# A change to a kernel

A Trainium2 kernel in raw Bass. Each change is traced through the code before it is run; then its result is given, and at the end why.

## The inputs

From the reference program:

~~~python
D_MODEL = 1024
BATCH = 1
SEQ = 512
DEPTH = 1
EPS = 1e-6
A_HEAD_DIM = 64
A_HEADS_PER_GROUP = 4
A_GROUPS = ((128, 1), (512, 4), (2048, 16))
A_HEADS = A_HEADS_PER_GROUP * len(A_GROUPS)
A_WIDTH = A_HEADS * A_HEAD_DIM
A_OUT = A_HEADS_PER_GROUP * A_HEAD_DIM
A_ROT_DIM = A_HEAD_DIM // 4
A_ROPE_THETA = 500000.0
B_HEADS = 8
B_NOPE = 64
B_ROPE = 32
B_QK = B_NOPE + B_ROPE
B_V = 64
B_Q_RANK = 512
B_KV_RANK = 256
B_ROPE_THETA = 10000.0
B_BLOCK = 128
B_OUT = B_HEADS * B_V
D_FF = 4 * D_MODEL
IN_A = 3 * A_WIDTH
IN_B = B_Q_RANK + B_KV_RANK + B_ROPE
IN_G = 2 * D_MODEL
IN_TOTAL = IN_A + IN_B + IN_G
CHUNK = 64
Q_BLOCK = 128
NEG_BIG = -1e30
EXP_CLIP = 60.0
D_MIX = D_MODEL
N_MIXERS = 4
GROUP_W = D_MIX // N_MIXERS
S5_CH = 16
S5_GROUPS = GROUP_W // S5_CH
S5_STATE = 64
S5_DT_MIN = 1e-3
S5_DT_MAX = 1e-1
HG_HEADS = 4
HG_DH = GROUP_W // HG_HEADS
FOX_HEADS = 4
FOX_DH = GROUP_W // FOX_HEADS
ML_HEADS = 4
ML_DH = GROUP_W // ML_HEADS
ML_CONV = 4
F32 = jnp.float32
def setup_inputs(seed=0):
    out = dict(first_inputs(seed))
    for name, value in second_inputs(seed + 1).items():
        if name != "x":
            out[name + "_2"] = value
    return out
def setup_inputs(seed=0):
    import zlib
    import numpy as np
    out = dict(_drawn_inputs(seed))
    spreads = {}
    factors = {'b_gate': 7.981,
     's5_lambda_re_2': 64.0,
     's5_c_re_2': 2.726,
     'mix_gain_2': 5.301,
     'ln_mix_pre_2': 3.481,
     'ln_mix_post_2': 4.694,
     'ln_ffn_pre_2': 4.369,
     'ln_ffn_post_2': 22.994,
     's5_b_re_2': 2.791,
     's5_b_im_2': 2.947,
     's5_c_im_2': 5.696}
    for name, (base, spread) in spreads.items():
        noise = np.random.default_rng([zlib.crc32(name.encode()), seed]).standard_normal(out[name].shape)
        drawn = base * np.exp(spread * noise) if base else spread * noise
        out[name] = jnp.asarray(drawn.astype(out[name].dtype))
    for name, factor in factors.items():
        out[name] = (out[name] * factor).astype(out[name].dtype)
    return out
~~~

## The kernel

This version passes the check below. Parts that the changes do not touch are left out, as marked.

~~~python
from contextlib import ExitStack
import numpy as np
import concourse.bass as bass
from concourse import mybir
ALU = mybir.AluOpType
ACT = mybir.ActivationFunctionType
AX = mybir.AxisListType
F32 = mybir.dt.float32
BF16 = mybir.dt.bfloat16
F32R = mybir.dt.float32r
P = 128
S = 512
T = S // P
# ... lines 14 to 17 left out
DH = 64
# ... lines 19 to 43 left out
        self.sem = sem
        self.base = 0
class Kernel:
    pass
class Split:
    def __init__(self, hi, lo):
        self.hi, self.lo = hi, lo
    def __getitem__(self, at):
        return Split(self.hi[at], self.lo[at])
def plain(x):
    return x.bitcast(F32)
def allocate(nc, ctx, d):
# ... lines 56 to 79 left out
    k.pb = [ctx.enter_context(nc.psum_tensor(f"bank{i}", [P, 512], F32)) for i in range(8)]
# ... lines 81 to 97 left out
class Piece:
    def __init__(self, src, at=0, per=1, row=0):
        self.src, self.at, self.per, self.row = src, at, per, row
# ... lines 101 to 107 left out
    before = k.chunks[g - SLOTS].landed if g >= SLOTS else 0
    k.chunks.append(Weights(pieces, before))
def columns_of(d, name, chunks, per, width, a, b, beside=None):
    out = []
    for i, c in enumerate(chunks):
        src = d[name][c].rearrange("p (k w) -> p k w", k=per)[:, :, a:b]
        out.append(Piece(src, i * per * (b - a), per) if beside is None else Piece(src, beside * (b - a), per, 2 * (b - a)))
# ... lines 115 to 118 left out
def issue_chunks(k, eng, upto):
    upto = min(upto, len(k.chunks))
    for g in range(k.issued, upto):
# ... lines 122 to 124 left out
        for p in k.chunks[g].pieces:
            if p.row:
                dst = k.raw[:, g % SLOTS, 0:p.per * p.row].rearrange("p (k w) -> p k w", k=p.per)
                dst = dst[:, :, p.at:p.at + p.src.shape[2]]
            elif p.per > 1:
                n = p.per * p.src.shape[2]
                dst = k.raw[:, g % SLOTS, p.at:p.at + n].rearrange("p (k w) -> p k w", k=p.per)
# ... lines 132 to 135 left out
def split_hi(k, act, upto):
    upto = min(upto, len(k.chunks))
    for g in range(k.hi_next, upto):
# ... lines 139 to 143 left out
        k.nc.scalar.copy(k.ring.hi[:, g % SLOTS, 0:n], k.raw[:, g % SLOTS, 0:n]).then_inc(k.w_hi.sem, 1)
    k.hi_next = max(k.hi_next, upto)
def split_lo(k, dve, upto):
    upto = min(upto, len(k.chunks))
    for g in range(k.lo_next, upto):
        n = k.chunks[g].n
        dve.wait_ge(k.w_hi.sem, g + 1)
        k.nc.vector.tensor_tensor(k.ring.lo[:, g % SLOTS, 0:n], k.raw[:, g % SLOTS, 0:n],
                                  plain(k.ring.hi[:, g % SLOTS, 0:n]), ALU.subtract).then_inc(k.w_split.sem, 1)
# ... lines 153 to 157 left out
def products(k, out, pairs, first, last):
    n = 0
    for a, b in pairs:
        for x, y in ((a.hi, b.hi), (a.hi, b.lo), (a.lo, b.hi)):
            mm = k.nc.tensor.matmul(out, x, y, start=first and n == 0, stop=last and n == 3 * len(pairs) - 1)
            n += 1
    return mm
# ... lines 165 to 182 left out
class Opening:
    def __init__(self, k, at):
        self.k = k
        self.gain = k.sb("op_gain", at[0], [P, D])
        self.xn = k.sb("op_xn", at[1], [P, 2, D])
        self.junk = k.sb("op_junk", at[2], [P, D])
# ... lines 189 to 208 left out
    def turn(self, pe, t):
        k = self.k
        if t >= 2:
            pe.wait_ge(self.low.sem, self.low.base + 2 * (t - 2) + 2)
        pe.wait_ge(self.scaled.sem, self.scaled.base + t + 1)
        for f in range(KD):
            mm = k.nc.tensor.transpose(self.banks(t)[f // 4][:, f % 4 * P:f % 4 * P + P],
                                       self.xn[:, t % 2, f * P:(f + 1) * P], k.ident[:, :])
            if f % 4 == 3:
                mm.then_inc(self.turned.sem, 1)
    def pe(self, pe, t):
        k = self.k
        if t == 0:
            pe.wait_ge(self.cols_in.sem, 16)
            pe.wait_ge(self.ident_in.sem, 16)
            for f in range(KD):
                mm = k.nc.tensor.transpose(k.pb[f // 4][:, f % 4 * P:f % 4 * P + P],
                                           col(k, "mix_pre", f).to_broadcast([P, P]), k.ident[:, :])
                if f % 4 == 3:
                    mm.then_inc(self.spread.sem, 1)
            self.turn(pe, 0)
        if t + 1 < T:
            self.turn(pe, t + 1)
        if t == 0:
            pe.wait_ge(self.gained.sem, 2)
        pe.wait_ge(self.low.sem, self.low.base + 2 * t + 2)
    def act(self, act):
# ... lines 236 to 238 left out
        def square(t):
# ... lines 240 to 242 left out
            nc.scalar.activation(self.junk[:, :], k.h[:, t, :], ACT.Square, scale=1.0 / 32,
                                 accum_out=self.ms[:, t:t + 1]).then_inc(self.sumsq.sem, 1)
        def high_part(t):
            for c in range(2):
                act.wait_ge(self.turned.sem, self.turned.base + 2 * t + c + 1)
                nc.scalar.copy(k.xT.hi[:, 4 * c:4 * c + 4, t * P:(t + 1) * P],
# ... lines 249 to 267 left out
    def dve(self, dve):
# ... lines 269 to 272 left out
        def scale(t):
# ... lines 274 to 278 left out
        def low_part(t):
            for c in range(2):
                dve.wait_ge(self.high.sem, self.high.base + 2 * t + c + 1)
                v.tensor_tensor(k.xT.lo[:, 4 * c:4 * c + 4, t * P:(t + 1) * P],
                                self.banks(t)[c][:, :].rearrange("p (f e) -> p f e", f=4),
                                plain(k.xT.hi[:, 4 * c:4 * c + 4, t * P:(t + 1) * P]),
# ... lines 285 to 288 left out
        scale(0)
        mean(1)
        scale(1)
        mean(2)
        low_part(0)
        scale(2)
# ... lines 295 to 297 left out
        scale(3)
# ... lines 299 to 306 left out
def stage_norm_T(k, tag, src, width, gain, dst, xn_kb, arrive=None, sync=None):
# ... lines 308 to 313 left out
    with nc.Block() as block:
# ... lines 315 to 319 left out
        def _(act):
# ... lines 321 to 325 left out
            for f in range(kt):
                act.wait_ge(turned.sem, turned.base + f + 1)
                nc.scalar.mul(dst.hi[:, f, :], k.pb[f % 4][:, :], col(k, gain, f)).then_inc(ev_act.sem, 1)
# ... lines 329 to 333 left out
        def _(dve):
# ... lines 335 to 341 left out
            for f in range(kt):
                dve.wait_ge(ev_act.sem, ev_act.base + f + 1)
                nc.vector.scalar_tensor_tensor(out=dst.lo[:, f, :], in0=k.pb[f % 4][:, :], scalar=col(k, gain, f),
                                               in1=plain(dst.hi[:, f, :]), op0=ALU.mult,
# ... lines 346 to 373 left out
def stage_gemm(k, steps, evac, owner=None, act_each=None, dve_each=None, dve_tail=None, pool=None,
# ... lines 375 to 393 left out
    with nc.Block() as block:
# ... lines 395 to 403 left out
        def _(pe):
            seen = set()
            for i, (g, j, out, pairs, first, last) in enumerate(steps):
# ... lines 407 to 417 left out
                mm = products(k, out, pairs, first, last)
                if last:
                    mm.then_inc(done.sem, 1)
                elif i in marks:
                    mm.then_inc(k.w_used.sem, 1)
# ... lines 423 to 474 left out
    free_act.base, free_dve.base = a, v
# ... lines 476 to 481 left out
class Beside:
# ... lines 483 to 494 left out
    def pe(self, pe, r):
        for u in self.span(r, len(self.units)):
            i, half = self.units[u]
            g, j, out, pairs, _, _ = self.steps[i]
            wait_chunk(self.k, pe, g)
            if half == 0 and j >= 2:
                pe.wait_ge(self.free.sem, self.free.base + j - 1)
            n = len(pairs) // 2
            mm = products(self.k, out, pairs[half * n:half * n + n], half == 0, half == 1)
            if half:
                mm.then_inc(self.done.sem, 1)
# ... lines 506 to 513 left out
            act.wait_ge(self.done.sem, self.done.base + j + 1)
            self.evac(act, j, out).then_inc(self.free.sem, 1)
            if i % 2:
                split_hi(self.k, act, min(self.steps[i][0] + 1 + LEAD, self.end + LEAD))
    def dve(self, dve, r):
        if r == 0:
            split_lo(self.k, dve, self.first + LEAD)
            return
        for i in self.tiles(r - 1):
            if i % 2:
                split_lo(self.k, dve, min(self.steps[i][0] + 1 + LEAD, self.end + LEAD))
# ... lines 525 to 531 stand in the diff
        k.sig(n) for n in ("att_scored", "att_negmax", "att_exp", "att_turned", "att_ptT_act", "att_ptT_dve",
                           "att_mixed", "att_out"))
    k.att_n += 1
    probs = k.sb(f"probs{k.att_n}", bufs_kb, [P, 2, 512])
    probsT = k.sb(f"probsT{k.att_n}", bufs_kb + 4, [P, 2, 512])
    ns = max(len(b["segs"]) for b in batches)
    mx = k.sb(f"mx{k.att_n}", bufs_kb + 8, [P, nb, ns])
    nm = k.sb(f"nm{k.att_n}", bufs_kb + 8.5, [P, nb, ns])
    ls = k.sb(f"ls{k.att_n}", bufs_kb + 9, [P, nb, ns])
    li = k.sb(f"li{k.att_n}", bufs_kb + 9.5, [P, nb, ns])
    chain = k.sig("dve_chain")
# ... lines 543 to 548 stand in the diff
            if beside is not None:
                beside.sync(sp)
        @block.tensor
        def _(pe):
            def scores(i):
                b = batches[i]
                if i >= 2:
                    pe.wait_ge(expd.sem, expd.base + i - 1)
                for (c0, c1), parts in zip(b["segs"], b["scores"]):
                    for m, (a, r, lo, hi, *row) in enumerate(parts):
                        at = dict(tile_position=(row[0], 0)) if row else {}
# ... lines 560 to 565 stand in the diff
                if i >= 2:
                    ev = (ev_act, ev_dve)[i % 2]
                    pe.wait_ge(ev.sem, ev.base + i // 2)
                for c in range(0, width(b), P):
                    mm = nc.tensor.transpose(k.pb[2 + i % 2][:, c:c + P], probs[:, i % 2, c:c + P], k.ident[:, :])
                mm.then_inc(turned.sem, 1)
            def mix(i):
                b = batches[i]
                ev = (ev_act, ev_dve)[i % 2]
                pe.wait_ge(ev.sem, ev.base + i // 2 + 1)
                if i >= 2:
                    pe.wait_ge(out_free.sem, out_free.base + i - 1)
                for n, ((c0, c1), vs) in enumerate(zip(b["segs"], b["values"])):
                    for m, v in enumerate(vs):
                        mm = nc.tensor.matmul(k.pb[4 + i % 2][:, n * DH:(n + 1) * DH],
# ... lines 581 to 587 stand in the diff
                        beside.pe(pe, i)
                if 1 <= i <= nb:
                    turn(i - 1)
                if i >= 2:
                    mix(i - 2)
        def evac(who, eng, i):
            w = width(batches[i])
            eng.wait_ge(turned.sem, turned.base + i + 1)
            if i >= 2:
                eng.wait_ge(mixed.sem, mixed.base + i - 1)
            copy_out(k, who, probsT[:, i % 2, 0:w], k.pb[2 + i % 2][:, 0:w]).then_inc(
                (ev_act if who == "act" else ev_dve).sem, 1)
        @block.scalar
        def _(act):
            for i in range(nb + 1):
                if i < nb:
                    b = batches[i]
                    act.wait_ge(negmax.sem, negmax.base + i + 1)
# ... lines 606 to 612 stand in the diff
                if i >= 1 and (i - 1) % 2 == 0:
                    evac("act", act, i - 1)
                if beside is not None:
                    beside.act(act, i)
            if lse is not None:
                act.wait_ge(expd.sem, expd.base + nb)
                nc.scalar.activation(mx[:, :, :], ls[:, :, :], ACT.Ln).then_inc(chain_act.sem, 1)
        @block.vector
        def _(dve):
            link = Chain(dve, chain)
            if lse is not None:
                link(nc.vector.memset(ls[:, :, :], 1.0))
            for i in range(nb + 2):
                if i < nb:
                    b = batches[i]
                    m = len(b["segs"])
# ... lines 629 to 635 stand in the diff
                    evac("dve", dve, i - 1)
                if beside is not None and i <= nb:
                    beside.dve(dve, i)
                if i >= 2:
                    j = i - 2
                    b = batches[j]
                    m = len(b["segs"])
                    dve.wait_ge(expd.sem, expd.base + j + 1)
                    link(nc.vector.reciprocal(li[:, j, 0:m], ls[:, j, 0:m]))
                    dve.wait_ge(mixed.sem, mixed.base + j + 1)
                    if m == 1:
                        nc.vector.tensor_scalar(b["out"], k.pb[4 + j % 2][:, 0:DH], li[:, j, 0:1], None,
                                                ALU.mult).then_inc(out_free.sem, 1)
                    else:
                        nc.vector.tensor_tensor(
                            b["out"], k.pb[4 + j % 2][:, 0:m * DH].rearrange("p (m e) -> p m e", m=m),
                            li[:, j, 0:m].unsqueeze(2).to_broadcast([P, m, DH]), ALU.mult).then_inc(out_free.sem, 1)
            if lse is not None:
                dve.wait_ge(chain_act.sem, chain_act.base + 1)
                for dst, i, n in lse:
                    nc.vector.tensor_tensor(dst, mx[:, i, 0:n], nm[:, i, 0:n], ALU.subtract)
                chain_act.base += 1
    for s in (scored, negmax, expd, turned, mixed, out_free):
        s.base += nb
    ev_act.base += (nb + 1) // 2
    ev_dve.base += nb // 2
    if beside is not None:
        beside.close()
def turned_as(bank, m, form=0):
    if form < 0:
        return bank[0:m, 0:-form * T].rearrange("p (t e) -> p t e", t=T)
    return bank[0:m, :].rearrange("p (a c) -> p c a", c=form) if form else bank[0:m, :]
def stage_turn(k, items, before=None, sync=None):
# ... lines 669 to 678 left out
    with nc.Block() as block:
# ... lines 680 to 684 left out
        def _(dve):
            if before is not None:
                before(dve).then_inc(fed.sem, 1)
            for j, (_, m, dst, gain, *form) in enumerate(items):
                src = turned_as(k.pb[j % 4], m, *form)
                if isinstance(dst, Split):
                    dve.wait_ge(ev_act.sem, a0 + j + 1)
                    nc.vector.scalar_tensor_tensor(out=dst.lo, in0=src, scalar=1.0 if gain is None else gain,
                                                   in1=plain(dst.hi), op0=ALU.mult,
# ... lines 694 to 698 left out
        def _(act):
            for j, (_, m, dst, gain, *form) in enumerate(items):
                src = turned_as(k.pb[j % 4], m, *form)
                if isinstance(dst, Split):
                    act.wait_ge(turned.sem, turned.base + j + 1)
                    nc.scalar.mul(dst.hi, src, 1.0 if gain is None else gain).then_inc(ev_act.sem, 1)
# ... lines 705 to 720 left out
    ev_act.base, ev_dve.base = a, v
# ... lines 722 to 730 left out
class Closing:
    def __init__(self, k, tag, g, lhs, phases, gain_name, at, pre=None, part=None, needs=None, out=None, aside=None):
# ... lines 733 to 736 left out
        self.gain = k.sb(f"cl_gain_{tag}", at[0], [P, D])
        self.z = k.sb(f"cl_z_{tag}", at[1], [P, D])
        self.junk = k.sb(f"cl_junk_{tag}", at[2], [P, D])
        if pre is not None:
            self.gain2 = k.sb(f"cl_gain2_{tag}", at[3], [P, D])
            self.xn = k.sb(f"cl_xn_{tag}", at[4], [P, 2, D])
# ... lines 743 to 747 left out
    def bank(self, t, c):
        return self.k.pb[4 * c + t]
# ... lines 750 to 761 left out
    def sync(self, sp, after=None):
# ... lines 763 to 782 left out
    def pe(self, pe, held=None):
        k, nc = self.k, self.k.nc
        def product(p, t, c, start, stop):
            g = self.first + 2 * p + c
            return products(k, self.bank(t, c)[:, :], [(self.lhs(f, t), slot(k, g, i * 512, i * 512 + 512))
                                                       for i, f in enumerate(self.phases[p])], start, stop)
        def turn(t):
            for f in range(KD):
                if f % 4 == 0:
                    pe.wait_ge(self.xs.sem, self.xs.base + 2 * t + f // 4 + 1)
                mm = nc.tensor.transpose(self.bank(t, f // 4)[:, f % 4 * P:f % 4 * P + P],
                                         self.xn[:, t % 2, f * P:(f + 1) * P], k.ident[:, :])
                if f % 4 == 3:
                    mm.then_inc(self.turned.sem, 1)
        last = len(self.phases) - 1
        for p in range(last):
            for c in range(2):
                wait_chunk(k, pe, self.first + 2 * p + c)
                if (p, c) in self.needs:
                    pe.wait_ge(*self.needs[p, c])
                for t in range(T):
                    if p == 0 and held:
                        pe.wait_ge(*held[4 * c + t])
                    mm = product(p, t, c, p == 0, False)
                mm.then_inc(k.w_used.sem, 1)
        for c in range(2):
            wait_chunk(k, pe, self.first + 2 * last + c)
        if (last, 0) in self.needs:
            pe.wait_ge(*self.needs[last, 0])
        for t in range(T):
            for c in range(2):
                product(last, t, c, last == 0, True).then_inc(self.done.sem, 1)
                if self.pre is not None and t >= 2 and c == 0:
                    turn(t - 2)
        if self.pre is not None:
            turn(2)
            if self.aside is not None:
                pe.wait_ge(self.low.sem, self.low.base + 2)
                self.aside.turn(pe, self.bank(0, 0))
            turn(3)
    def square_y(self, act, t, c):
        nc, x = self.k.nc, 2 * t + c
        if self.part is None:
# ... lines 826 to 829 left out
            src = self.bank(t, c)[:, :]
# ... lines 831 to 836 left out
        nc.scalar.activation(self.junk[:, self.cols(c)], src, ACT.Square, scale=1.0 / 32,
                             accum_out=self.ms[:, x:x + 1]).then_inc(self.sq_y.sem, 1)
    def square_h(self, act, t):
        for c in range(2):
# ... lines 841 to 843 left out
            self.k.nc.scalar.activation(self.junk[:, self.cols(c)], self.k.h[:, t, self.cols(c)], ACT.Square, scale=1.0 / 32,
                                        accum_out=self.ms[:, x:x + 1]).then_inc(self.sq_h.sem, 1)
    def high_part(self, act, t):
        for c in range(2):
            act.wait_ge(self.turned.sem, self.turned.base + 2 * t + c + 1)
            self.k.nc.scalar.copy(self.k.xT.hi[:, 4 * c:4 * c + 4, t * P:(t + 1) * P],
                                  self.bank(t, c)[:, :].rearrange("p (f e) -> p f e", f=4)).then_inc(self.high.sem, 1)
# ... lines 851 to 855 left out
    def act(self, act):
# ... lines 857 to 873 left out
        if norm:
            self.high_part(act, 3)
            if self.aside is not None:
                self.aside.keep(act, self.bank(0, 0))
# ... lines 878 to 893 left out
    def dve(self, dve):
# ... lines 895 to 897 left out
        def take(t, c):
            x = 2 * t + c
            if self.part is None:
# ... lines 901 to 906 left out
                v.tensor_tensor(self.z[:, self.cols(c)], self.bank(t, c)[:, :], self.gain[:, self.cols(c)],
                                ALU.mult).then_inc(self.scaled.sem, 1)
            else:
                dve.wait_ge(self.done.sem, self.done.base + x + 1)
                y = self.part[:, t, self.cols(c)]
                v.tensor_tensor(y, y, self.bank(t, c)[:, :], ALU.add).then_inc(self.taken.sem, 1)
# ... lines 913 to 915 left out
        def scale(t, c):
# ... lines 917 to 936 left out
        def low_part(t):
            for c in range(2):
                dve.wait_ge(self.high.sem, self.high.base + 2 * t + c + 1)
                hi = plain(k.xT.hi[:, 4 * c:4 * c + 4, t * P:(t + 1) * P])
                v.tensor_tensor(k.xT.lo[:, 4 * c:4 * c + 4, t * P:(t + 1) * P],
                                self.bank(t, c)[:, :].rearrange("p (f e) -> p f e", f=4), hi,
                                ALU.subtract).then_inc(self.low.sem, 1)
        if self.aside is not None:
            self.aside.scale(dve)
# ... lines 946 to 950 left out
        for t in range(T):
            if self.part is not None:
                take(t, 1)
                scale(t, 0)
# ... lines 955 to 958 left out
            else:
                scale(t, 1)
# ... lines 961 to 1004 left out
def gemm(k, g, kt, per, tiles, j, banks=range(8)):
    steps = []
    for k0 in range(0, kt, per):
        k1 = min(k0 + per, kt)
        for n, (m, cols, lhs, rhs, (c0, width, row)) in enumerate(tiles):
            pairs = []
            for f in range(k0, k1):
                w = slot(k, g, (f - k0) * row + c0, (f - k0) * row + c0 + width)
# ... lines 1013 to 1016 left out
def token_tiles(lhs, cols, row):
    return [(P, n, lambda f, t=t, perm=perm: lhs(perm, f, t), None, (c0, n, row)) for c0, n, perm in cols for t in range(T)]
def feature_tiles(rhs, cols, row, m=P):
    return [(m, S, None, lambda f: rhs[:, f, :], (c0, m, row)) for c0 in cols]
FULL_DEPTH = ((0, 1, 2, 3), (4, 5, 6, 7))
FFN2_DEPTH = ((0, 1, 2, 3), (8, 9), (4, 5, 6, 7))
def first_block(k):
# ... lines 1024 to 1055 left out
    qkT = lambda grp, f, lo: qk[lo:lo + DH, grp, :, f * P:(f + 1) * P]
# ... lines 1057 to 1067 left out
    batches, lse = [], []
    for grp in range(3):
        for h in range(A_HEADS):
            lo = DH * (h % 2)
            q, kk = qkT(grp, h // 2, lo), qkT(grp, 2 + h // 2, lo)
            if grp:
                mask = (k.mask_d4, k.mask_d16)[grp - 1]
                batches.append(dict(
                    segs=[(t * P, (t + 1) * P) for t in range(T)],
                    scores=[[(q[:, t, :], kk[:, t, :], t * P, (t + 1) * P),
# ... lines 1078 to 1080 left out
                lse.append((oA[:, grp, :, 256 + h], len(batches) - 1, T))
            else:
                for t in range(T):
# ... lines 1084 to 1086 left out
                    batches.append(dict(
                        segs=[(0, w)],
                        scores=[[(q[:, t, :], kk[:, a:b, :], 0, w),
# ... lines 1090 to 1092 left out
                    lse.append((oA[:, grp, t, 256 + h:257 + h], len(batches) - 1, 1))
# ... lines 1094 to 1099 left out
    stage_attention(k, batches, DH ** -0.5, 185, lse, Beside(k, steps, evac_gates, len(batches)))
# ... lines 1101 to 1150 left out
    batches = []
    for t in range(T):
        for h in range(B_HEADS):
            batches.append(dict(
                segs=[(0, S)], scores=[[(qTb[0:96, h, t * P:(t + 1) * P], kTb[0:96, h, :], 0, S)]],
                values=[[vB[:, u, h, :] for u in range(T)]], out=oB[:, t, h * DH:(h + 1) * DH]))
    stage_attention(k, batches, B_QK ** -0.5, 185)
# ... lines 1158 to 1169 left out
    def low(dve, f):
        dve.wait_ge(high.sem, high.base + f + 1)
        return nc.vector.tensor_tensor(mixT.lo[:, f, :], ga[:, f, :], plain(mixT.hi[:, f, :]), ALU.subtract)
# ... lines 1173 to 1184 left out
    def split_sum(act, j):
        if j < 2 * KD:
            nc.scalar.activation(gates[:, j, :], gates[:, j, :], ACT.Sigmoid).then_inc(gate_made.sem, 1)
        for f in (j - KD - 2,) if j < 2 * KD else (KD - 2, KD - 1):
            if f >= 0:
                act.wait_ge(summed.sem, summed.base + f + 1)
                nc.scalar.copy(mixT.hi[:, f, :], ga[:, f, :]).then_inc(high.sem, 1)
# ... lines 1192 to 1228 left out
    def evac_ff(who, eng, j, ps):
# ... lines 1230 to 1233 left out
        if who == "act":
# ... lines 1235 to 1238 left out
            return nc.scalar.activation(hid.hi[:, f, :], r[:, n % 2, :], ACT.Square)
        nc.vector.tensor_tensor(r2[:, n % 2, :], r[:, n % 2, :], r[:, n % 2, :], ALU.mult).then_inc(rr.sem, 1)
        eng.wait_ge(rr.sem, rr.base + n + 1)
        return nc.vector.tensor_tensor(hid.lo[:, f, :], r2[:, n % 2, :], plain(hid.hi[:, f, :]), ALU.subtract)
# ... lines 1243 to 1259 left out
def stage_combine(k, oA):
# ... lines 1261 to 1268 left out
    with nc.Block() as block:
# ... lines 1270 to 1294 left out
        def _(act):
            act.wait_ge(done.sem, 3)
            nc.scalar.activation(w3[:, :, :, :], w3[:, :, :, :], ACT.Exp).then_inc(done.sem, 1)
    return oc
def second_block(k, out):
    nc, g = k.nc, k.g
    fm = k.sb("fm", 104, [P, 14, S])
    grow = k.sb("grow", 132, [P, 3, S])
    tm = k.sb("tm", 138, [P, 5, T, 256])
    k.fm, k.grow, k.tm = fm, grow, tm
# ... lines 1305 to 1356 left out
    def high_part(act, j):
        if j < len(tile) and tile[j][0] == "up":
            act.wait_ge(taken.sem, b_taken + j + 1)
            nc.scalar.copy(hid.hi[:, tile[j][2], :], full[:, tile[j][1] % 2, :]).then_inc(high.sem, 1)
    def low_part(dve, j):
        if j and tile[j - 1][0] == "up":
# ... lines 1363 to 1365 left out
            nc.vector.tensor_tensor(hid.lo[:, f, :], full[:, n % 2, :], plain(hid.hi[:, f, :]),
# ... lines 1367 to 1370 left out
def s5_poles(k):
# ... lines 1372 to 1376 left out
    def by_act(act):
        a.activation(DT, col(k, "log_dt", 0, 8), ACT.Exp).then_inc(hand.sem, 1)
        act.wait_ge(hand.sem, 2)
        a.activation(MAG, MAG, ACT.Exp).then_inc(hand.sem, 1)
# ... lines 1381 to 1420 left out
class S5Inputs:
# ... lines 1422 to 1435 left out
    def scale(self, dve):
# ... lines 1437 to 1449 left out
    def turn(self, pe, bank):
        k = self.k
        pe.wait_ge(self.scaled.sem, self.scaled.base)
        for c in range(2):
            for jj in range(2):
                x = k.nc.tensor.transpose(bank[:, (2 * c + jj) * P:(2 * c + jj + 1) * P],
                                          self.bb[:, c, 4 * jj:4 * jj + 4, :].rearrange("p j c -> p (j c)"),
                                          k.ident[:, :])
        x.then_inc(self.turned.sem, 1)
    def keep(self, act, bank):
        act.wait_ge(self.turned.sem, self.turned.base + 1)
        self.k.nc.scalar.copy(self.bT[:, :, :, :].rearrange("p c j e -> p (c j e)"), bank[:, :])
# ... lines 1462 to 1493 left out
def stage_proj2(k, g):
    nc = k.nc
    fm, grow, tm = k.fm, k.grow, k.tm
# ... lines 1497 to 1501 left out
    uT = fm[:, 0:2, :]
# ... lines 1503 to 1523 left out
    def copy(act, j):
        ps = outs[j]
        if j < j_tm:
# ... lines 1527 to 1532 left out
            if FOX_Q <= f < FOX_Q + 2:
                return nc.scalar.mul(fm[:, f, :], ps, DH ** -0.5)
            return nc.scalar.copy(fm[:, f, :], ps)
# ... lines 1536 to 1538 left out
        at = 2 if i == 0 else 0
        return nc.scalar.copy(tm[:, at:at + 2, t, :], ps.rearrange("p (m e) -> p m e", m=2))
    with nc.Block() as block:
# ... lines 1542 to 1545 left out
        def _(pe):
            def inject(n):
# ... lines 1548 to 1552 left out
                for c in range(2):
                    mm = nc.tensor.matmul(k.pb[4 + c][:, :], bT[q:q + 32, c, n // 4, :], uT[q:q + 32, n // 4, :],
                                          start=True, stop=True, tile_position=(q, 0))
                mm.then_inc(bu.sem, 1)
            def project(n):
                q = 32 * (n % 4)
                pe.wait_ge(prod.sem, prod.base + n + 1)
                nc.tensor.matmul(k.pb[6 + n // 4][q:q + 32, :], cT[:, 0, n, :], bufs[n % 2][:, 0, :], start=True,
                                 stop=False, tile_position=(0, q), skip_group_check=True)
                nc.tensor.matmul(k.pb[6 + n // 4][q:q + 32, :], cT[:, 2, n, :], ei[:, n, :], start=False,
                                 stop=True, tile_position=(0, q), skip_group_check=True).then_inc(out_done.sem, 1)
            seen = set()
            for i, (c, j, out, pairs, start, last) in enumerate(steps):
# ... lines 1566 to 1575 left out
                mm = products(k, out, pairs, start, last)
                if last:
                    mm.then_inc(done.sem, 1)
                elif i in marks:
                    mm.then_inc(k.w_used.sem, 1)
# ... lines 1581 to 1638 left out
def stage_s5_gelu(k, yS, g):
# ... lines 1640 to 1649 left out
    with nc.Block() as block:
# ... lines 1651 to 1655 left out
        def _(dve):
# ... lines 1657 to 1664 left out
            v.tensor_tensor(gs.lo[:, :, :], gT[:, :, :], plain(gs.hi[:, :, :]), ALU.subtract).then_inc(hand.sem, 1)
# ... lines 1666 to 1671 left out
        def _(act):
            act.wait_ge(hand.sem, hand.base + 1)
            nc.scalar.activation(t1[:, :, :], t1[:, :, :], ACT.Sigmoid,
                                 scale=2.0 * float(np.sqrt(2.0 / np.pi))).then_inc(hand.sem, 1)
            act.wait_ge(hand.sem, hand.base + 3)
            nc.scalar.copy(gs.hi[:, :, :], gT[:, :, :]).then_inc(hand.sem, 1)
# ... lines 1678 to 1682 left out
        def _(pe):
# ... lines 1684 to 1688 left out
            for t in range(T):
                for f in range(2):
                    c = (t % 2) * 256 + f * P
                    mm = nc.tensor.transpose(k.pb[4 + t // 2][:, c:c + P], gT[:, f, t * P:(t + 1) * P], k.ident[:, :])
                mm.then_inc(turned.sem, 1)
# ... lines 1694 to 1697 left out
def stage_gate_rows(k):
# ... lines 1699 to 1712 left out
    with nc.Block() as block:
        @block.sync
        def _(sp):
            sp.wait_ge(split.sem, split.base + 2)
            sp.wait_ge(ones.sem, ones.base + 3)
            for dst, row, i in ((k.f_left, 0, 0), (k.f_right, 2, 1), (k.m_row, 0, 2)):
                for p in range(2):
                    sp.dma_start(plain(dst[row + p::32, :]), plain(parts[i][0:4, p, :])).then_inc(moved.sem, 16)
        @block.scalar
        def _(act):
            act.wait_ge(hand.sem, hand.base + 1)
            nc.scalar.activation(e[0:4, :, :], e[0:4, :, :], ACT.Exp).then_inc(hand.sem, 1)
# ... lines 1725 to 1727 left out
            nc.scalar.activation(k.mcol[:, :, :].rearrange("p t h -> p (t h)"), k.pb[1][:, 0:16], ACT.Exp)
        @block.vector
        def _(dve):
# ... lines 1731 to 1740 left out
            R = [rows[0:4, i, :] for i in range(5)]
# ... lines 1742 to 1750 left out
            for i, row in enumerate((0, 1, 3)):
                x = v.tensor_copy(parts[i][0:4, 0, :], R[row])
            x.then_inc(split.sem, 1)
            dve.wait_ge(split.sem, split.base + 1)
            for i, row in enumerate((0, 1, 3)):
                x = v.tensor_tensor(parts[i][0:4, 1, :], R[row], plain(parts[i][0:4, 0, :]), ALU.subtract)
# ... lines 1757 to 1764 left out
        def _(pe):
            pe.wait_ge(hand.sem, hand.base + 4)
            for t in range(T):
                nc.tensor.transpose(k.pb[0][:, 4 * t:4 * t + 4], rows[0:4, 2, t * P:(t + 1) * P], k.ident[0:4, 0:4])
                mm = nc.tensor.transpose(k.pb[1][:, 4 * t:4 * t + 4], rows[0:4, 4, t * P:(t + 1) * P],
                                         k.ident[0:4, 0:4])
            mm.then_inc(hand.sem, 1)
# ... lines 1772 to 1775 left out
class Convolution:
    def __init__(self, k):
        self.k = k
        k.conv = k.sb("conv", 32, [P, 4, S])
        self.cs = k.sb("convs", 40, [P, 4, S])
        self.summed, self.sigmoid = k.sig("conv_summed"), k.sig("conv_sigmoid")
    def sync(self, sp):
        pass
    def pe(self, pe, r):
        pass
    def act(self, act, r):
        if r == 5:
            for f in range(4):
                act.wait_ge(self.summed.sem, self.summed.base + f + 1)
                self.k.nc.scalar.activation(self.cs[:, f, :], self.k.conv[:, f, :],
                                            ACT.Sigmoid).then_inc(self.sigmoid.sem, 1)
    def dve(self, dve, r):
        k, v, cv = self.k, self.k.nc.vector, self.k.conv
        if r < 4:
            link = Chain(dve, k.sig("dve_chain"))
            x = k.fm[:, 10 + r, :]
            link(v.tensor_scalar(cv[:, r, :], x, col(k, "conv_w", 4 * r + 3), None, ALU.mult))
            for i in (1, 2):
                link(v.scalar_tensor_tensor(out=cv[:, r, i:], in0=x[:, 0:S - i],
                                            scalar=col(k, "conv_w", 4 * r + 3 - i), in1=cv[:, r, i:],
                                            op0=ALU.mult, op1=ALU.add))
            v.scalar_tensor_tensor(out=cv[:, r, 3:], in0=x[:, 0:S - 3], scalar=col(k, "conv_w", 4 * r),
                                   in1=cv[:, r, 3:], op0=ALU.mult, op1=ALU.add).then_inc(self.summed.sem, 1)
        elif 8 <= r < 12:
            f = r - 8
            dve.wait_ge(self.sigmoid.sem, self.sigmoid.base + f + 1)
            v.scalar_tensor_tensor(out=cv[:, f, :], in0=self.cs[:, f, :], scalar=1.0 if f < 2 else DH ** -0.5,
                                   in1=cv[:, f, :], op0=ALU.mult, op1=ALU.mult)
    def close(self):
        self.summed.base += 4
# ... lines 1811 to 1820 stand in the diff
                scores=[[(q[:, t * P:w], kk[:, 0:w], 0, w),
                         (k.f_left[32 * h:32 * h + 4, t * P:w], k.f_right[32 * h:32 * h + 4, 0:w], 0, w, 32 * h),
# ... lines 1823 to 1829 stand in the diff
    v1 = k.sb("v_one", 158, [P, T, 4, DH + 1])
    chain = k.sig("dve_chain")
    v1_made = k.sig("v_one_made")
    decay = k.sb("ml_decay", 163, [P, 2, S])
    pT = k.sb("ml_pT", 190.5, [P, 2, T, S])
    nb = 16
    dm, qk, ex, pp, mixed, outd = (k.sig(x) for x in ("ml_logs", "ml_scores", "ml_decay", "ml_probs", "ml_mixed", "ml_out"))
    dn = k.sb("ml_den", 167.125, [P, 3, T])
    with nc.Block() as block:
        @block.tensor
        def _(pe):
            def scores(b):
                h, u = divmod(b, T)
                lo = DH * (h % 2)
                c0 = u * P
                if b >= 2:
                    pe.wait_ge(ex.sem, ex.base + b - 1)
                nc.tensor.matmul(k.pb[b % 2][:, c0:S], k.f_right[32 * h:32 * h + 2, 0:P],
                                 k.m_row[32 * h:32 * h + 2, c0:S], start=True, stop=False,
                                 tile_position=(32 * h, 0), skip_group_check=True)
                nc.tensor.matmul(k.pb[b % 2][:, c0:c0 + P], k.identb[:, :], k.mask_col[:, :], start=False,
                                 stop=True, skip_group_check=True).then_inc(dm.sem, 1)
                if b >= 2:
                    pe.wait_ge(pp.sem, pp.base + b - 1)
                nc.tensor.matmul(k.pb[2 + b % 2][:, c0:S], cv[lo:lo + DH, 2 + h // 2, c0:c0 + P],
                                 cv[lo:lo + DH, h // 2, c0:S], start=True, stop=True).then_inc(qk.sem, 1)
            def mix(h):
                pe.wait_ge(pp.sem, pp.base + 4 * h + 4)
                if h == 0:
                    pe.wait_ge(v1_made.sem, v1_made.base + 2)
                if h >= 2:
                    pe.wait_ge(outd.sem, outd.base + h - 1)
                for t in range(T):
                    for u in range(t + 1):
                        mm = nc.tensor.matmul(k.pb[4 + h % 2][:, t * 65:t * 65 + 65], pT[:, h % 2, u, t * P:(t + 1) * P],
                                              v1[:, u, h, :], start=u == 0, stop=u == t, skip_group_check=True)
                mm.then_inc(mixed.sem, 1)
            for h in range(5):
                if h < 4:
                    for u in range(T):
                        scores(4 * h + u)
                if h >= 1:
                    mix(h - 1)
        @block.scalar
        def _(act):
            for b in range(nb):
# ... lines 1876 to 1880 left out
                nc.scalar.activation(decay[:, b % 2, u * P:S], k.pb[b % 2][:, u * P:S], ACT.Exp,
                                     bias=k.acol[:, u, h:h + 1]).then_inc(ex.sem, 1)
        @block.vector
        def _(dve):
# ... lines 1885 to 1899 left out
            for b in range(nb):
# ... lines 1901 to 1911 left out
    for s in (dm, qk, ex, pp):
        s.base += nb
# ... lines 1914 to 1917 left out
class HgrnGates:
    def __init__(self, k):
# ... lines 1920 to 1922 left out
        self.kk = k.sb("hg_k", 168, [P, 2, S])
        self.rst = k.sb("hg_reset", 178.5, [P, 2, S])
        self.X = k.sb("hg_x", 182.5, [P, 2, 2, S])
        self.lbt = k.sb("hg_lbt", 206.5, [P, 4, 2])
        self.hand = k.sig("hg_hand")
    def act(self, act, r):
        k, X, lbt, hand, a = self.k, self.X, self.lbt, self.hand, self.k.nc.scalar
        z = k.fm[:, 4:6, :]
        if r == 3:
            link = Chain(act, k.sig("act_chain"))
            act.wait_ge(hand.sem, hand.base + 1)
            a.activation(lbt[:, 0, :], lbt[:, 0, :], ACT.Exp)
            link(a.activation(X[:, 0], X[:, 0], ACT.Exp))
            a.activation(X[:, 0], X[:, 0], ACT.Ln, bias=1.0)
            a.activation(X[:, 1], X[:, 1], ACT.Exp).then_inc(hand.sem, 1)
        elif r == 7:
            act.wait_ge(hand.sem, hand.base + 3)
            a.activation(X[:, 1], X[:, 1], ACT.Ln, bias=1.0)
            a.activation(self.kk[:, :, :], z, ACT.Sigmoid, scale=-1.0).then_inc(hand.sem, 1)
    def dve(self, dve, r):
        k, X, lf, lbt, rst, hand, v = self.k, self.X, self.lf, self.lbt, self.rst, self.hand, self.k.nc.vector
        link = Chain(dve, k.sig("dve_chain"))
        z = k.fm[:, 4:6, :]
        if r == 1:
            lb = col(k, "hg_lb", 0, 2)
            v.tensor_tensor(lbt[:, 0, :], lb, lb, ALU.subtract)
            v.tensor_scalar(X[:, 1], z, -1.0, 60.0, ALU.mult, ALU.min)
            v.tensor_scalar(lf[:, :, :], z, 0.0, None, ALU.min)
            link(v.tensor_scalar(X[:, 0], z, -1.0, None, ALU.mult))
            v.tensor_tensor(X[:, 0], X[:, 0], z, ALU.min).then_inc(hand.sem, 1)
        elif r == 5:
# ... lines 1954 to 1959 left out
            link(v.tensor_tensor(lf[:, :, :], lf[:, :, :], X[:, 0], ALU.subtract))
            v.tensor_tensor(X[:, 1], X[:, 1], lbt[:, 2, :].unsqueeze(2).to_broadcast([P, 2, S]),
                            ALU.mult).then_inc(hand.sem, 1)
        elif r == 10:
# ... lines 1964 to 1966 left out
            link(v.tensor_tensor(lf[:, :, :], lf[:, :, :], X[:, 1], ALU.add))
            v.tensor_tensor(self.kk[:, :, :], self.kk[:, :, :],
# ... lines 1969 to 1974 left out
def stage_hgrn(k, hg):
    nc = k.nc
    q = k.fm[:, 2:4, :]
    lf, b, kk, rst, X = hg.lf, hg.b, hg.kk, hg.rst, hg.X
# ... lines 1979 to 1988 left out
    with nc.Block() as block:
        @block.gpsimd
        def _(pool):
            g = nc.gpsimd
            for i in range(1, 8):
                n = halves[i]
                x, bb = cut(X[:, i % 2], n), cut(b[:, :, :], n)
# ... lines 1996 to 2004 left out
        def _(dve):
            v = nc.vector
            link = Chain(dve, chain)
            def exponents(i):
                n = halves[i]
                x = cut(X[:, i % 2], n)
# ... lines 2011 to 2020 left out
            def operands(i):
# ... lines 2022 to 2025 left out
                x, zz = cut(X[:, i % 2], n), cut(Z[:, i % 2], n)
                v.tensor_tensor(zz[:, :, 1, :], x[:, :, 1, :], cut(q, n)[:, :, 1, :], ALU.mult)
                v.tensor_tensor(zz[:, :, 0, :], x[:, :, 0, :], cut(kk[:, :, :], n)[:, :, 0, :],
# ... lines 2029 to 2051 left out
        def _(act):
            for i in range(1, nl):
# ... lines 2054 to 2057 left out
                nc.scalar.activation(X[:, i % 2], X[:, i % 2], ACT.Exp).then_inc(ex.sem, 1)
        @block.tensor
        def _(pe):
            for i in range(nl):
                if i >= 1:
                    pe.wait_ge(zr.sem, zr.base + i)
                for h in range(4):
# ... lines 2065 to 2067 left out
                    lo, f = DH * (h % 2), h // 2
                    L = kk[lo:lo + DH, f, :] if i == 0 else Z[lo:lo + DH, i % 2, f, :]
                    R = q[lo:lo + DH, f, :] if i == 0 else Z[lo:lo + DH, i % 2, f, :]
# ... lines 2071 to 2078 left out
                    for s0, t0, w, c in blocks:
                        mm = nc.tensor.matmul(ps[:, c:c + w], L[:, s0:s0 + P], R[:, t0:t0 + w], start=True, stop=True,
                                              skip_group_check=True)
                    mm.then_inc(sc.sem, 1)
# ... lines 2083 to 2085 left out
    at = {(0, 1): 0, (2, 3): 1, (0, 2): 2, (0, 3): 3, (1, 2): 4, (1, 3): 5}
    with nc.Block() as block:
        @block.tensor
        def _(pe):
            for h in range(4):
                for t in range(T):
                    for u in range(t + 1):
                        a = acc[:, h, t * P:(t + 1) * P] if u == t else off[:, h, at[(u, t)], :]
                        mm = nc.tensor.matmul(k.pb[4 + h][:, t * DH:(t + 1) * DH], a, k.tm[:, 0, u, h * DH:(h + 1) * DH],
                                              start=u == 0, stop=u == t, skip_group_check=True)
                mm.then_inc(mixed.sem, 1)
# ... lines 2097 to 2104 left out
        def _(dve):
            first.means(dve, ((0, 256), (512, 1024)), 1)
            first.scale(dve, ((0, 256), (512, 1024)), 1)
# ... lines 2108 to 2112 left out
    with nc.Block() as block:
# ... lines 2114 to 2120 left out
        def _(dve):
            first.means(dve, ((256, 512),), 2)
            first.scale(dve, ((256, 512),), 2)
class HeadNorms:
# ... lines 2125 to 2152 left out
    def means(self, dve, cols, n):
# ... lines 2154 to 2157 left out
        for i, c in enumerate(cols):
            dve.wait_ge(self.squared.sem, self.squared.base - len(cols) + i + 1)
            h = slice(c[0] // DH, c[1] // DH)
            link(v.tensor_reduce(ss[:, :, h], self.heads(self.sq, c), AX.X, ALU.add))
            if c[0] == 0:
                link(v.tensor_reduce(self.s4[:, :], ss[:, :, 0:4], AX.X, ALU.add))
# ... lines 2164 to 2166 left out
    def scale(self, dve, cols, n):
# ... lines 2168 to 2180 left out
        c0 = 768 if n == 1 else 256
        v.tensor_tensor(k.ycat[:, :, c0:c0 + 256], k.ycat[:, :, c0:c0 + 256], sg[:, 2 - n], ALU.mult)
def order_weights(k):
# ... lines 2184 to 2198 left out
    for q in range(MLP1_PARTS):
        whole("w_ff1", range(4 * q, 4 * q + 4))
        first = 8 * (q // 2) + 2 * (q % 2)
        at = (0, 1, 4, 5) if q < MLP1_PARTS - 1 else (0, 4, 1, 5)
        whole("w_ff2", [first + i for i in at])
    for name, pair, a, b in PROJ2_FEATURES:
        add_weights(k, *columns_of(d, name, pair, 4, 512 if name == "w_fm" else 352, a, b))
# ... lines 2206 to 2221 left out
def chunked(w, width, per):
    kk, n = w.shape
    return np.ascontiguousarray(w.reshape(kk // P // per, per, P, n // width, width)
# ... lines 2225 to 2227 left out
def constants():
    bf = mybir.dt.np(BF16)
    c = {"ident": np.eye(P, dtype=np.float32), "identb": np.eye(P).astype(bf)}
    q, kk = np.arange(P)[:, None], np.arange(3 * P)[None, :] - P
    c["mask_band"] = np.where(np.abs(q - kk) <= 64, 0.0, NEG).astype(bf)
# ... lines 2233 to 2254 left out
def layout(x):
# ... lines 2256 to 2290 left out
    at = dict(s5u=0, hgq=256, hgf=512, hgi=768, hgg=1024, foxq=1280, foxk=1536, foxv=1792, mlq=2052, mlk=2308,
              mlv=2564, mlo=2820)
    part = lambda *names: [w[:, at[n]:at[n] + 256] for n in names]
# ... lines 2294 to 2339 left out
~~~

## The check

Each version is built for the chip and then run in the instruction-level simulator with its race detector on. The run must end, and the outputs must be finite and agree with the reference within bounds. A version can fail by a data race, a semaphore race, a deadlock, NaN or inf, wrong values, a read of memory that it has not written, or a refusal by the build. The simulator fills memory that was never written with NaN and refuses most reads of bytes that still belong to an earlier tile.

## Change 1, to the kernel above

~~~diff
--- before.py
+++ after.py
@@ -525,7 +525,7 @@
     def close(self):
         self.done.base += len(self.steps)
         self.free.base += len(self.steps)
-def stage_attention(k, batches, scale, bufs_kb, lse=None, beside=None):
+def stage_attention(k, batches, scale, bufs_kb, lse=None, beside=None, paired=False):
     nc = k.nc
     nb = len(batches)
     scored, negmax, expd, turned, ev_act, ev_dve, mixed, out_free = (
@@ -543,6 +543,8 @@
     chain_act = k.sig("act_chain")
     def width(b):
         return b["segs"][-1][1]
+    def bank(i):
+        return k.pb[(0, 1, 6, 7)[i % 4]] if paired else k.pb[i % 2]
     with nc.Block() as block:
         @block.sync
         def _(sp):
@@ -560,6 +562,18 @@
                         mm = nc.tensor.matmul(k.pb[i % 2][:, lo:hi], a, r, start=m == 0,
                                               stop=m == len(parts) - 1, skip_group_check=True, **at)
                 mm.then_inc(scored.sem, 1)
+            def scores_of_pair(i):
+                if i >= 4:
+                    pe.wait_ge(expd.sem, expd.base + i - 2)
+                n = len(batches[i]["scores"][0])
+                for m in range(n):
+                    for ii in (i, i + 1):
+                        a, r, lo, hi, *row = batches[ii]["scores"][0][m]
+                        at = dict(tile_position=(row[0], 0)) if row else {}
+                        mm = nc.tensor.matmul(bank(ii)[:, lo:hi], a, r, start=m == 0, stop=m == n - 1,
+                                              skip_group_check=True, **at)
+                        if m == n - 1:
+                            mm.then_inc(scored.sem, 1)
             def turn(i):
                 b = batches[i]
                 pe.wait_ge(expd.sem, expd.base + i + 1)
@@ -581,7 +595,18 @@
                                               probsT[:, i % 2, c0 + m * P:c0 + (m + 1) * P], v,
                                               start=m == 0, stop=m == len(vs) - 1, skip_group_check=True)
                 mm.then_inc(mixed.sem, 1)
-            for i in range(nb + 2):
+            for i in range(0, nb + 4, 2) if paired else ():
+                if i < nb:
+                    scores_of_pair(i)
+                    beside.pe(pe, i)
+                    beside.pe(pe, i + 1)
+                if 2 <= i <= nb:
+                    turn(i - 2)
+                    turn(i - 1)
+                if i >= 4:
+                    mix(i - 4)
+                    mix(i - 3)
+            for i in range(nb + 2) if not paired else ():
                 if i < nb:
                     scores(i)
                     if beside is not None:
@@ -606,7 +631,7 @@
                     if i >= 2:
                         act.wait_ge(turned.sem, turned.base + i - 1)
                     for n, (c0, c1) in enumerate(b["segs"]):
-                        e = nc.scalar.activation(probs[:, i % 2, c0:c1], k.pb[i % 2][:, c0:c1], ACT.Exp,
+                        e = nc.scalar.activation(probs[:, i % 2, c0:c1], bank(i)[:, c0:c1], ACT.Exp,
                                                  bias=nm[:, i, n:n + 1], scale=scale,
                                                  accum_out=ls[:, i, n:n + 1])
                     e.then_inc(expd.sem, 1)
@@ -629,7 +654,7 @@
                     dve.wait_ge(scored.sem, scored.base + i + 1)
                     w = width(b)
                     link(nc.vector.tensor_reduce(
-                        mx[:, i, 0:m], k.pb[i % 2][:, 0:w].rearrange("p (m w) -> p m w", m=m), AX.X, ALU.max))
+                        mx[:, i, 0:m], bank(i)[:, 0:w].rearrange("p (m w) -> p m w", m=m), AX.X, ALU.max))
                     nc.vector.tensor_scalar(nm[:, i, 0:m], mx[:, i, 0:m], -scale, None,
                                             ALU.mult).then_inc(negmax.sem, 1)
                 if 1 <= i <= nb and (i - 1) % 2 == 1:
@@ -1811,10 +1836,10 @@
         self.sigmoid.base += 4
 def stage_fox(k):
     batches = []
-    for h in range(4):
-        lo = DH * (h % 2)
-        q, kk = k.fm[lo:lo + DH, 6 + h // 2, :], k.fm[lo:lo + DH, 8 + h // 2, :]
-        for t in range(T):
+    for pair in range(2):
+        for t, h in ((t, 2 * pair + i) for t in range(T) for i in range(2)):
+            lo = DH * (h % 2)
+            q, kk = k.fm[lo:lo + DH, 6 + h // 2, :], k.fm[lo:lo + DH, 8 + h // 2, :]
             w = (t + 1) * P
             batches.append(dict(
                 segs=[(0, w)],
@@ -1823,7 +1848,7 @@
                          (k.identb[:, :], k.mask_row[:, :], t * P, w)]],
                 values=[[k.tm[:, 2, u, h * DH:(h + 1) * DH] for u in range(t + 1)]],
                 out=k.ycat[:, t, 512 + h * DH:512 + (h + 1) * DH]))
-    stage_attention(k, batches, 1.0, 158, beside=Convolution(k))
+    stage_attention(k, batches, 1.0, 158, beside=Convolution(k), paired=True)
 def stage_mlstm(k, hg):
     nc = k.nc
     cv = k.conv
~~~

### Trace

1. The hunks, in order.
- H1: `stage_attention` gains `paired=False`.
- H2: `bank(i)` gives `pb[(0,1,6,7)[i % 4]]` when paired, else `pb[i % 2]`.
- H3: new `scores_of_pair(i)`: waits on `expd`, interleaves the matmuls of batches i and i+1 into `bank(ii)`, increments `scored` once per batch.
- H4: a paired PE loop, i = 0, 2, ..., nb+2, calling `scores_of_pair`, `turn` twice, `mix` twice; touches `expd`, `turned`, `ev_act`, `ev_dve`, `mixed`, `out_free`, banks 2 to 5.
- H5: the ACT Exp reads `bank(i)`.
- H6: the DVE max reads `bank(i)`.
- H7: `stage_fox` orders batches as (pair, t, head in pair).
- H8: `stage_fox` passes `paired=True`; nb = 16, beside is `Convolution`.

2. Unpaired callers. `bank(i)` is `pb[i % 2]`, the paired loop iterates over `()`, and the old loop runs. The two calls in `first_block` emit the same instructions as before.

3. Banks 6 and 7. Does anything else use them in this block? `Convolution.pe` is `pass`, and its ACT and DVE work is SBUF only. `turn` uses banks 2 and 3, `mix` banks 4 and 5. `stage_proj2` writes `pb[6 + n // 4]` in an earlier block; the lines that evacuate it are left out. Each batch opens with `start=m == 0` over `0:w`, so every column read later is written first.

4. Reuse of a score bank. At i = 4 the pair writes banks 0 and 1, held by batches 0 and 1. The wait is `expd.base + i - 2` = 2, so Exps 0 and 1 are complete. Each Exp waited on `negmax` i+1, which follows the max through `link`, so the DVE read is complete too. At i = 8: wait 6, batches 4 and 5, banks 0 and 1. At i = 14: wait 12, batches 10 and 11, banks 6 and 7. The count matches on all three trips.

5. Accumulation flags. The two groups of a pair lie in different banks, so one `start=True` cannot clear the bits of the other. Both batches share t, hence the same n = 3 parts and the same w. `scored` rises in order i, i+1, which the DVE wait `scored.base + i + 1` expects.

6. Row tiles into one bank. The Trainium skill, PSUM — Partial Sum Buffer, states that different row tiles must not write one bank at once, and that this was measured for row tiles of one tiling mode. For pair 0 the order is: m=0 rows 0-63 to bank A, rows 64-127 to bank B; m=1 row 0 (K=4) to A, row 32 to B; m=2 full array to A, then B. Neighbouring matmuls now always target different banks. Within one batch, the writes to its bank have successive sizes 64-row, 32-row and full, so no two of one tiling mode meet there; a later batch that reuses the bank comes behind the `expd` wait of step 4. The measured collision case does not arise.

7. PE order, by hand: S(0,1); S(2,3), turn0, turn1; S(4,5), turn2, turn3, mix0, mix1; S(6,7), turn4, turn5, mix2, mix3; and so on. At i = 16: turn14, turn15, mix12, mix13. At i = 18: `2 <= i <= nb` is false, then mix14, mix15. All 16 of each are issued, so the base updates by nb hold.

8. ACT order: Exp0; Exp1, evac0; Exp2; Exp3, evac2; Exp4; Exp5, evac4. Exp i waits `negmax` i+1 and `turned` i-1. `evac` i waits `turned` i+1 and, for i >= 2, `mixed.base + i - 1`, because `probsT` has two slots. So evac2 needs mix0, and evac4 needs mix2.

9. DVE order: max0; max1; max2, evac1, out0; max3, out1; max4, evac3, out2. Here `out j` waits `expd` j+1 and `mixed.base + j + 1`. So out0, issued at DVE trip i = 2, needs mix0, and max3 stands behind it on the same queue.

10. Does mix0 come in time? In the old order mix(0) followed turn(1) at trip 2. In the new order it follows S(4,5), turn2 and turn3. Running the three queues:
- PE issues S(0,1) and S(2,3) with no waits: `scored` = 4.
- DVE does max0, max1, max2: `negmax` = 3. ACT does Exp0 and Exp1: `expd` = 2.
- PE does turn0 and turn1: `turned` = 2. ACT does evac0 (`ev_act` +1) and Exp2 (`negmax` 3, `turned` 1): `expd` = 3. DVE does evac1 (`ev_dve` +1).
- DVE reaches out0: `dve.wait_ge(expd.sem, expd.base + j + 1)` passes, the reciprocal runs, then `dve.wait_ge(mixed.sem, mixed.base + j + 1)` blocks with `mixed` = 0.
- PE does S(4,5) (`expd` >= 2), then turn2 (`expd` >= 3, `ev_act` >= 1): `turned` = 3.
- PE reaches turn3: `pe.wait_ge(expd.sem, expd.base + i + 1)` needs 4, and `expd` = 3.
- ACT is at trip 3: `act.wait_ge(negmax.sem, negmax.base + i + 1)` needs 4, and `negmax` = 3.
- `negmax` 4 comes from DVE trip 3, behind the blocked wait on `mixed`.
- `mixed` rises only in `mix`, and mix0 is issued on PE after turn3.

The cycle is PE turn3 → `expd` 4 → ACT Exp3 → `negmax` 4 → DVE trip 3 → `mixed` 1 → PE mix0 → behind turn3. Every link is a printed wait in a fixed queue order, so it holds on every schedule.

11. Could `Convolution` break the cycle? Its `dve` for r < 4 increments only `dve_chain` and `summed`; its `act` acts at r = 5 only. Neither touches `mixed`, `negmax` or `expd`. The cycle stands.

12. Races before the stall. `probs` slot 0: Exp2 waits `turned` 1, so turn0 has read it. Bank 2: turn2 waits `ev_act.base + 1`, so evac0 has emptied it. Banks 0 and 1 at S(4,5) are covered in step 4. DVE max2 on bank 6 waits `scored` 3, the last write to that bank. No unordered access precedes the stall.

13. H7 values. With h = 2*pair + i, `lo`, the `fm` rows 6 + h//2 and 8 + h//2, the `tm` columns and the `ycat` columns all follow h as before; only the order moves. `Convolution` trips r = 0..16 do not depend on batch content.

14. Build. No SBUF is added. The new matmuls take the same operands and `tile_position` as `scores`, with outputs of at most 512 fp32 columns in one bank. Each `then_inc` sits on a matmul.

15. Weighing. Steps 3 to 6 and 12 close the bank and slot hazards, and step 14 finds no ground for a refusal. Step 10 gives a wait cycle among PE, ACT and DVE in `stage_fox`, certain on every schedule, reached at the third PE trip. The forecast is a deadlock, with PE stopped at turn3, ACT at the `negmax` wait of trip 3 and DVE at the `mixed` wait for batch 0.

Verdict before the run: it deadlocks (chance of passing: 2 in 100).

### Result

The version deadlocked.

~~~text
DeadlockException: Deadlock detected!
simulate(): machine quiescent with 13 timeline(s) still parked — deadlock:
  Core 0: DVE waits for PE, PE waits for ACT, ACT waits for DVE.
  Core 0: DVE is stuck at I-9357 (TensorScalarPtr, kernel.py:672): att_mixed (Sem139) is 56 and must be >= 57. PE I-9075 (Matmult, kernel.py:594) would add 1, but comes 3 instructions after I-9071, where PE is stuck; 15 more instructions would add to it.
  Core 0: PE is stuck at I-9071 (EventSemaphore, just before kernel.py:584): att_exp (Sem135) is 59 and must be >= 60. ACT I-9250 (Activation, kernel.py:634) would add 1, but comes 1 instruction after I-9249, where ACT is stuck; 12 more instr
~~~

## Trying a fix

Step 10 found it: with earlier calls leaving 56, `att_mixed` 57 is mix0 and `att_exp` 60 is Exp3 for turn3; the ACT line is cut off. The repair issues `mix(i - 4)` between the two turns, keeping scores paired.

~~~diff
--- before.py
+++ after.py
@@ -603,7 +603,9 @@
                 if 2 <= i <= nb:
                     turn(i - 2)
+                if i >= 4:
+                    mix(i - 4)
+                if 2 <= i <= nb:
                     turn(i - 1)
                 if i >= 4:
-                    mix(i - 4)
                     mix(i - 3)
             for i in range(nb + 2) if not paired else ():
~~~

mix0 now needs only evac0, behind Exp1; it frees out0, max3, Exp3 and turn3. In general turn(j) needs mix(j - 3), now always issued earlier, and mix(j) needs scores(j + 1), also earlier. The tail issues turn14, mix12, turn15, mix13, mix14, mix15, so all base counts hold. The remaining risk is a fault hidden behind the stall: row tiles of neighbouring banks, or banks 6 and 7 holding something from left-out lines. Passing is likely. Chance of passing: 88 in 100.

The patched version passed the check.

The run confirms that the deadlock is gone in the simulator; the patched version was not run on a chip. The patch cures the cycle by issue order alone: no wait changes and scores stay paired, but from the third PE trip on the two turns of a trip no longer stand back to back. "needs only evac0" holds for mix0's own wait; mix0 still stands behind turn2, which waits for Exp2. That earlier calls leave 56 rests partly on left-out lines.

## Why change 1 failed

Each wait holds back what follows it on its queue, so an issue order that closes a circle of waits stops every schedule; the code decides this. In the unpaired loop mix(0) followed turn(1) at trip 2, which needs only `negmax` 2 above its base. A chip would hang too: the Trainium skill, Debugging Trainium Hangs, names unsatisfiable semaphore waits as a cause (not run on a chip).

The trace in hindsight. Step 10 decided it, and step 11 rightly ruled out `Convolution`. Step 3 rested partly on left-out lines that evacuate banks 6 and 7 in `stage_proj2`; the patched version uses the same banks and passed the simulator. Step 6 read the row-tile warning as limited to one tiling mode, the case that was measured, though the rule that it quotes first is worded without that limit; the order of the score matmuls within a pair is unchanged in the patched version, and its safety on a chip is not shown by the run. The trace named no second fault.

To carry over. When a raw Bass change delays a stage in one engine's software pipeline, check every wait on that stage's semaphore in the other engines' loops, and run the queues by hand for the first trips to see whether the wait now stands ahead of work that the delayed stage needs.
